# A change to a kernel

A Trainium2 kernel in Tile for eight cores. Each change is traced through the code before it is run; then its result is given, and at the end why.

## The inputs

From the reference program:

~~~python
D_MODEL = 1024
BATCH = 1
SEQ = 1024
DEPTH = 1
N_BRANCHES = 4
MIX_W = D_MODEL // 4
N_GROUPS = 4
GROUP_W = MIX_W // N_GROUPS
POOL_WINDOWS = (2, 4, 8, 16)
SHORT_CONV_K = 3
CONFORMER_CONV_K = 31
CHUNK = 128
COL_POOL = 0
COL_SCONV = MIX_W
COL_CONF = 4 * MIX_W
COL_GMLP = 6 * MIX_W
COL_GATE = 8 * MIX_W
IN_COLS = COL_GATE + N_BRANCHES * D_MODEL
MEM_LEN = 256
N_XA_HEADS = 4
XA_HEAD_DIM = D_MODEL // N_XA_HEADS
N_EXPERTS = 16
N_EXPERT_GROUPS = 4
EXPERTS_PER_GROUP = N_EXPERTS // N_EXPERT_GROUPS
GROUP_SCORE_TOPK = 2
TOP_K = 2
D_EXPERT = D_MODEL // 4
ALPHA = (2 * DEPTH) ** 0.25
BETA = (8 * DEPTH) ** -0.25
LN_EPS = 1e-5
kernel_name = 'hybrid_gated_pool_conv_gmlp_xattn_grouped_moe'
~~~

The reference program's inputs, by name, type and shape, before any split over the cores:

~~~text
x: bfloat16 [1, 1024, 1024]
mem: bfloat16 [1, 256, 1024]
w_in: bfloat16 [1, 1024, 6144]
b_gate: bfloat16 [1, 4096]
pool_w: bfloat16 [1, 4, 64, 64]
pool_scale: bfloat16 [1, 256]
sc_conv_w: bfloat16 [1, 3, 256]
cf_conv_w: bfloat16 [1, 31, 256]
cf_ln_g: bfloat16 [1, 256]
cf_ln_b: bfloat16 [1, 256]
gm_ln_g: bfloat16 [1, 256]
gm_ln_b: bfloat16 [1, 256]
gm_ws: bfloat16 [1, 4, 128, 128]
gm_bs: bfloat16 [1, 4, 128]
w_branch: bfloat16 [1, 4, 256, 1024]
w_out: bfloat16 [1, 1024, 1024]
ln1_g: bfloat16 [1, 1024]
ln1_b: bfloat16 [1, 1024]
xa_wq: bfloat16 [1, 1024, 1024]
xa_wkv: bfloat16 [1, 1024, 2048]
xa_wo: bfloat16 [1, 1024, 1024]
ln2_g: bfloat16 [1, 1024]
ln2_b: bfloat16 [1, 1024]
router_w: bfloat16 [1024, 16]
router_b: bfloat16 [16]
moe_w_gu: bfloat16 [1, 16, 1024, 512]
moe_w_down: bfloat16 [1, 16, 256, 1024]
ln3_g: bfloat16 [1, 1024]
ln3_b: bfloat16 [1, 1024]
~~~

## The kernel

This version passes the check below. Parts that the changes do not touch are left out, as marked.

~~~python
import numpy as np
from contextlib import ExitStack
import concourse.bass as bass
from concourse import mybir
from concourse.libnrt import PhysicalAddress, get_dma_mask_from_physical, logical_to_physical_core_id
from concourse.kernels.custom_comms.operand import DstId, remote_transfer
from concourse.replica_groups import get_hbm_peer
F32 = mybir.dt.float32
I32 = mybir.dt.int32
BF16 = mybir.dt.bfloat16
ACT = mybir.ActivationFunctionType
ALU = mybir.AluOpType
AX = mybir.AxisListType
POOL = mybir.EngineType.Pool
FB = [mybir.EngineType.PE, mybir.EngineType.DVE, mybir.EngineType.Activation, mybir.EngineType.SP]
NCORES = 8
TOK = 128
D = 1024
HALO = 32
TH = TOK + HALO
TP = TH + TOK
NE = 16
CAP = 48
EPS = 1e-5
ALPHA = 2.0 ** 0.25
BRS = 0.5 / ALPHA
GROUPS = [list(range(8))]
def input_shard_spec():
    return {}
def _tables():
# ... lines 31 to 43 left out
    iota = np.tile(np.arange(CAP, dtype=np.float32) - 128.0, (128, 1))
    low = np.tile((np.triu(np.ones((4, 4), np.float32)) * 2.0 ** -126).reshape(1, 16), (128, 1))
# ... lines 46 to 48 left out
def _phys(lg, slot):
    return logical_to_physical_core_id(lg, slot, trn_type="TRN2")
def kernel(tc, ins, outs):
    nc = tc.nc
    out = outs[0]
    V = nc.vector
# ... lines 55 to 59 left out
    def wview(ap):
        return ap.rearrange("(k p) n -> p k n", p=128)
    def after(dma, dep):
        tc.add_manual_dep(dma.ins, dep.ins.name,
                          mybir.DependencyInfo(mybir.DependencyClass.Sync, mybir.DependencyReason.DATA),
                          reason="load order")
    def pair_send(cc, sem, dst, src):
        for arm in tc.SwitchCoreId([POOL], n=128):
            peer = get_hbm_peer(arm.pa)
            cc.remote_dma_fused([remote_transfer(dst_ids=[DstId(rid=peer.peer_routing_id, pnc=peer.peer_pid)],
                                                 dma_engine_mask=peer.peer_dma_mask, remote_sem=sem.sem, src=src, dst=dst)])
        cc.wait_inc(sem, 16, acquire=[dst])
# ... lines 72 to 75 left out
    with (
        tc.sbuf_pool(name="const", bufs=1) as cp,
        tc.sbuf_pool(name="wts", bufs=1) as wp,
        tc.sbuf_pool(name="act", bufs=1) as ap,
# ... lines 80 to 83 left out
    ):
        def pst(shape, dt=F32):
            return ps.tile(shape, dt, tag="ps", name="ps")
        def pe_warm(n):
            p_ = pst([128, 512])
            for _ in range(n):
                nc.tensor.matmul(p_[:], lhsT=ident, rhs=xo[:, 0:512], start=True, stop=True)
        def pbk(n=512):
            return psb.tile([128, n], F32, tag="pb", name="pb")
# ... lines 93 to 95 left out
        xo = ap.tile([128, D], BF16, name="xo")
        xh = ep.tile([HALO, D], BF16, name="xh")
        xp = ep.tile([128, D], BF16, name="xp")
        per = cp.tile([128, 35], F32, name="per")
        cst = cp.tile([128, 272 + CAP], BF16, name="cst")
        vr1 = cp.tile([68, 128], BF16, name="vr1")
        bgr = cp.tile([16, 128], BF16, name="bgr")
        vr2 = cp.tile([10, 128], BF16, name="vr2")
        vr3 = cp.tile([32, 128], BF16, name="vr3")
        ident, tri, iota, low = cst[:, 0:128], cst[:, 128:256], cst[:, 256:256 + CAP], cst[:, 256 + CAP:272 + CAP]
        ws_in = cp.tile([128, 4, 128], BF16, name="ws_in")
        pw_in = cp.tile([128, 2, 64], BF16, name="pw_in")
        gmrow = cp.tile([1, 512], BF16, name="gmrow")
        memt = ep.tile([128, 2, D], BF16, name="memt")
        wk = ep.tile([128, 8, 128], BF16, name="wk")
        wv = ep.tile([128, 8, 128], BF16, name="wv")
        kvw = wview(ins["xa_wkv"][0])
        wout = wp.tile([128, 8, D], BF16, name="wout", tag="wout")
        wq = wp.tile([128, 8, D], BF16, name="wq", tag="wq")
        kv = ap.tile([128, 8, 512], BF16, name="kv")
        brP = ap.tile([128, 4, 2, 128], BF16, name="brP")
        mgR = ap.tile([128, 4, 128], BF16, name="mgR")
        l1b = cp.tile([128, 2, D], BF16, name="l1b")
        wbr = ep.tile([128, 4, 2, 512], BF16, name="wbr")
        def v128(ap_):
            return ap_.rearrange("(r c) -> r c", c=128)
        def load_in(c0, parts=1):
            t = ep.tile([128, 8, 512], BF16, name="w%d" % c0, tag="w%d" % c0)
            n = 8 // parts
            for q in range(parts):
                nc.sync.dma_start(out=t[:, q * n:q * n + n, :], in_=w_in[:, q * n:q * n + n, c0:c0 + 512])
            return t
        def load_gate(b, dep=None):
            t = ep.tile([128, 8, 512], BF16, name="wg%d" % b, tag=("wg0", "wg1", "w1024", "w1536")[b])
            d = nc.sync.dma_start(out=t[:], in_=w_in[:, :, bass.ds(half * 512 + (2048 + b * 1024), 512)])
            if dep is not None:
                after(d, dep)
            return t
        vpos = {"cf": 0, "sc": 62, "bg": 68, "cf_ln_g": 0, "cf_ln_b": 2, "pool_scale": 4, "gm_bs": 6,
                "ln1_g": 10, "ln1_b": 18, "ln2_g": 26, "ln2_b": 34}
        def vcol(nm, i):
            return vc2[:, vpos[nm] + i:vpos[nm] + i + 1]
        def scw(i):
            return scv[:, i:i + 1]
        def rstd_of(mv, eps):
            ve = sp.tile([128, 1], F32, tag="ve", name="ve")
            V.tensor_scalar(ve[:], mv[:, 1:2], eps, None, ALU.add)
            rs = sp.tile([128, 1], F32, tag="rs", name="rs")
            nc.gpsimd.tensor_tensor(rs[:], ve[:], mhalf[:], ALU.pow)
            return rs
        def std_of(mv):
            sd = sp.tile([128, 1], F32, tag="sd", name="sd")
            nc.scalar.activation(sd[:], mv[:, 1:2], ACT.Sqrt, bias=epsv[:])
            return sd
        def recip(sd):
            rs = sp.tile([128, 1], F32, tag="rs", name="rs")
            V.reciprocal(rs[:], sd[:])
            return rs
        def sqrt_table():
            nc.scalar.activation(warm5[:], epsv[0:1, :], ACT.Sqrt)
        cca = ctx.enter_context(ExitStack())
# ... lines 157 to 182 left out
        ones1 = cp.tile([1, 128], BF16, name="ones1")
        V.memset(ones1[:], 1.0)
        mhalf = cp.tile([128, 1], F32, name="mhalf")
        V.memset(mhalf[:], -0.5)
        epsv = cp.tile([128, 1], F32, name="epsv")
        V.memset(epsv[:], EPS / (ALPHA * ALPHA))
        warm5 = cp.tile([1, 1], F32, name="warm5")
        bd = cp.tile([128, 2, 128], BF16, name="bd")
        V.memset(bd[:], 0.0)
        warm = cp.tile([1, 1], F32, name="warm")
# ... lines 193 to 195 left out
        cfb = cp.tile([128, 62], BF16, name="cfb")
        nc.scalar.copy(cfb[:], vps[:, 0:62])
        vc1 = cp.tile([128, 68], F32, name="vc1")
        V.tensor_copy(vc1[:], vps[:])
        xT = ap.tile([128, 8, TP], BF16, name="xT")
        V.tensor_scalar(xh[:], xh[:], per[:HALO, 34:35], None, ALU.mult)
        for k in range(0, 8, 4):
# ... lines 203 to 207 left out
            if k:
                nc.scalar.copy(xT[:, k:k + 4, 0:TH], p1[:])
            else:
                V.tensor_copy(xT[:, k:k + 4, 0:TH], p1[:])
        diag = ep.tile([128, 62, 128], BF16, name="diag")
# ... lines 213 to 219 left out
        def proj2(wt, c, n=TH):
            p_ = pst([128, 2, n])
            for h in range(2):
                for k in range(8):
                    last_mm[0] = nc.tensor.matmul(p_[:, h, :], lhsT=wt[:, k, c + h * 128:c + h * 128 + 128],
                                                  rhs=xT[:, k, TH - n:TH], start=k == 0, stop=k == 7)
            return p_
# ... lines 227 to 237 left out
        th = ep.tile([128, 2, TH], F32, name="th")
        nc.scalar.activation(th[:], pb[:], ACT.Tanh, scale=0.5)
        z = ep.tile([128, 2, TH], BF16, name="z")
        V.scalar_tensor_tensor(z[:], th[:], 1.0, pa[:], ALU.add, ALU.mult)
# ... lines 242 to 252 left out
        uv = ep.tile([128, 512], F32, name="uv")
        nc.scalar.activation(uv[:], puv[:], ACT.Gelu_apprx_tanh)
        st2 = sp.tile([128, 6], F32, tag="st", name="st")
        mv2 = sp.tile([128, 2], F32, tag="mv", name="mv")
        V.bn_stats(st2[:], uv[:, 256:512])
        V.bn_aggr(mv2[:], st2[:])
        rs2 = rstd_of(mv2, EPS)
        pcg = proj2(w_s2, 256)
        got_s2 = last_mm[0]
        after(nc.sync.dma_start(out=wk[:], in_=kvw[:, :, bass.ds(pid * 128, 128)]), got_s2)
        after(nc.sync.dma_start(out=wv[:], in_=kvw[:, :, bass.ds(pid * 128 + 1024, 128)]), got_s2)
# ... lines 264 to 267 left out
        cg = ep.tile([128, 2, TH], F32, name="cg")
        nc.scalar.copy(cg[:], pcg[:])
        pbg = proj2(w_s2, 0, 128)
        bg = ep.tile([128, 2, 128], F32, name="bg")
        nc.scalar.copy(bg[:], pbg[:])
        pgb = pst([128, 512])
        nc.tensor.matmul(pgb[:], lhsT=ones1[:], rhs=gmrow[:], start=True, stop=True)
        gmb = ep.tile([128, 512], F32, name="gmb")
        nc.scalar.mul(gmb[:], pgb[:], BRS)
        wsm = ep.tile([128, 4, 128], BF16, name="wsm")
        wsT = ep.tile([128, 4, 128], BF16, name="wsT")
# ... lines 279 to 281 left out
        for g in range(4):
            nc.tensor.transpose(pw[:, g, :], wsm[:, g, :], ident)
        nc.scalar.copy(wsT[:], pw[:])
        vps2 = pst([128, 10], BF16)
        nc.tensor.transpose(vps2[:], vr2[:], ident[:10, :10])
        vc2 = cp.tile([128, 42], F32, name="vc2")
        V.tensor_copy(vc2[:, 0:10], vps2[:])
        halfv = cp.tile([128, 4], F32, name="halfv")
        V.tensor_scalar(halfv[:], vc2[:, 0:4], 0.5, None, ALU.mult)
        brv = cp.tile([128, 10], F32, name="brv")
        V.tensor_scalar(brv[:, 0:4], vc2[:, 0:4], 0.5 * BRS, None, ALU.mult)
        V.tensor_scalar(brv[:, 4:10], vc2[:, 4:10], BRS, None, ALU.mult)
        scv = cp.tile([128, 6], F32, name="scv")
# ... lines 295 to 297 left out
        hbg = cp.tile([128, 16], F32, name="hbg")
        V.tensor_scalar(hbg[:], vps3[:], 0.5, None, ALU.mult)
        vn = ep.tile([128, 256], F32, name="vn")
        vb = ep.tile([128, 256], BF16, name="vb")
# ... lines 302 to 305 left out
        for k in range(8):
            nc.tensor.transpose(pp_[:, k, :], xp[:, bass.ts(k, 128)], ident)
        nc.scalar.copy(xT[:, :, TH:TP], pp_[:])
        brT = ep.tile([128, 4, 2, 128], BF16, name="brT")
        st = sp.tile([128, 6], F32, tag="st", name="st")
        mv = sp.tile([128, 2], F32, tag="mv", name="mv")
        V.bn_stats(st[:], pcv[:])
        V.bn_aggr(mv[:], st[:])
        rs = rstd_of(mv, 4.0 * EPS)
        cn = ep.tile([128, 256], BF16, name="cn")
        V.tensor_scalar(cn[:], pcv[:], mv[:, 0:1], rs[:], ALU.subtract, ALU.mult)
        pxs = proj2(w_s1, 256)
        pz = proj2(w_s1, 0)
        wgt.append(load_gate(2, last_mm[0]))
        cx = ep.tile([128, 2, TH], F32, name="cx")
        V.tensor_tensor(cx[:], cg[:], pxs[:], ALU.mult)
        zp = ep.tile([128, 2, TH], F32, name="zp")
        nc.scalar.copy(zp[:], pz[:])
        psv = pst([128, 256])
        for g in range(4):
            nc.tensor.matmul(psv[:, g * 64:(g + 1) * 64], lhsT=wsT[:, g, :], rhs=vb[:, g * 64:(g + 1) * 64],
                             start=True, stop=True)
        dt_ = ep.tile([128, 256], BF16, name="dt_")
# ... lines 329 to 331 left out
        pct = psb.tile([128, 2, 128], BF16, tag="pb", name="pct")
        for h in range(2):
            nc.tensor.transpose(pct[:, h, :], cn[:, h * 128:(h + 1) * 128], ident)
        for h in range(2):
            yh = es.tile([128, 128], F32, tag="yh", name="yh")
            tn = es.tile([128, 128], F32, tag="tn", name="tn")
            nc.scalar.activation(tn[:], pct[:, h, :], ACT.Tanh, scale=halfv[:, h:h + 1], bias=halfv[:, 2 + h:3 + h])
            V.tensor_scalar(yh[:], pct[:, h, :], brv[:, h:h + 1], brv[:, 2 + h:3 + h], ALU.mult, ALU.add)
            V.scalar_tensor_tensor(brT[:, 2, h, :], tn[:], 1.0, yh[:], ALU.add, ALU.mult)
        pdt = psb.tile([128, 2, 128], BF16, tag="pb", name="pdt")
        for h in range(2):
            nc.tensor.transpose(pdt[:, h, :], dt_[:, h * 128:(h + 1) * 128], ident)
        nc.scalar.copy(brT[:, 3, :, :], pdt[:])
        for g in range(4):
            o = (g % 2) * 64
            nc.gpsimd.tensor_copy(bd[o:o + 64, g // 2, o:o + 64], pw_in[o:o + 64, g // 2, :])
        acc = ep.tile([128, 2, 128], F32, name="acc")
        for h in range(2):
            V.tensor_scalar(acc[:, h], cx[:, h, 30:158], scw(0 + h), None, ALU.mult)
            V.scalar_tensor_tensor(acc[:, h], cx[:, h, 31:159], scw(2 + h), acc[:, h], ALU.mult, ALU.add)
            V.scalar_tensor_tensor(acc[:, h], cx[:, h, 32:160], scw(4 + h), acc[:, h], ALU.mult, ALU.add)
        nc.gpsimd.tensor_tensor(brT[:, 1], acc[:], bg[:], ALU.mult)
        s2 = ep.tile([128, 2, TH], F32, name="s2")
        s4 = ep.tile([128, 2, TH], F32, name="s4")
        s8 = ep.tile([128, TH], F32, name="s8")
        S = ep.tile([128, 2, 128], F32, name="S")
        pl = ep.tile([128, 2, 128], BF16, name="pl")
        V.tensor_tensor(s2[:, :, 1:TH], zp[:, :, 1:TH], zp[:, :, 0:TH - 1], ALU.add)
        nc.scalar.copy(S[0:64, 0, :], s2[0:64, 0, 32:160])
        V.tensor_tensor(s4[:, :, 3:TH], s2[:, :, 3:TH], s2[:, :, 1:TH - 2], ALU.add)
        nc.scalar.copy(S[64:128, 0, :], s4[64:128, 0, 32:160])
        V.tensor_tensor(s8[:, 7:TH], s4[:, 1, 7:TH], s4[:, 1, 3:TH - 4], ALU.add)
        nc.scalar.copy(S[0:64, 1, :], s8[0:64, 32:160])
        V.tensor_tensor(S[64:128, 1, :], s8[64:128, 32:160], s8[64:128, 24:152], ALU.add)
        perv = per[:, 0:34].rearrange("p (h t) -> p h t", h=2)
        V.tensor_tensor(S[:, :, 0:16], S[:, :, 0:16], perv[:, :, 0:16], ALU.mult)
        pa_ = pst([128, 2, 128])
        for h in range(2):
            V.scalar_tensor_tensor(pl[:, h], S[:, h], per[:, h * 17 + 16:h * 17 + 17], zp[:, h, 32:160], ALU.mult, ALU.subtract)
        gts = []
        def gate(b, mid=None):
            wg = wgt[b]
            gt = ep.tile([128, 4, 256], F32, name="gt%d" % b)
            gts.append(gt)
            for jj in range(0, 4, 2):
                pg = pst([128, 2, 256])
                for j in range(2):
                    c = (jj + j) * 128
                    for k in range(8):
                        mm = nc.tensor.matmul(pg[:, j, :], lhsT=wg[:, k, c:c + 128], rhs=xT[:, k, HALO:TP],
                                              start=k == 0, stop=k == 7)
                for j in range(2):
                    i = b * 4 + jj + j
                    nc.scalar.activation(gt[:, jj + j, :], pg[:, j, :], ACT.Tanh, scale=0.5, bias=hbg[:, i:i + 1])
                if mid is not None and jj == 0:
                    mid()
            return mm
        macc = [ep.tile([128, 4, 128], F32, name="macc%d" % s) for s in range(2)]
        mgO = ap.tile([128, 4, 128], BF16, name="mgO")
        mgP = ap.tile([128, 4, 128], BF16, name="mgP")
        def term(b, s, j0=0, nj=4):
            br, mg = ((brT, mgO), (brP, mgP))[s]
            js = slice(j0, j0 + nj)
            pt = pst([128, nj, 128])
            for j in range(nj):
                c = (j0 + j) * 128
                for k in range(2):
                    nc.tensor.matmul(pt[:, j, :], lhsT=wbr[:, b, k, c:c + 128], rhs=br[:, b, k, :], start=k == 0, stop=k == 1)
            gsl = gts[b][:, js, s * 128:(s + 1) * 128]
            if b == 0:
                V.scalar_tensor_tensor(macc[s][:, js], gsl, 1.0, pt[:], ALU.add, ALU.mult)
            else:
                tm = es.tile([128, 4, 128], F32, tag="tm", name="tm", bufs=3)
                V.scalar_tensor_tensor(tm[:, 0:nj], gsl, 1.0, pt[:], ALU.add, ALU.mult)
                if b < 3:
                    nc.gpsimd.tensor_tensor(macc[s][:, js], macc[s][:, js], tm[:, 0:nj], ALU.add)
                else:
                    return lambda eng: eng.tensor_tensor(mg[:, js], macc[s][:, js], tm[:, 0:nj], ALU.add)
        memT = ep.tile([128, 8, 256], BF16, name="memT")
        def mem_t(a):
            for k in range(0, 8, 4):
                pm = psb.tile([128, 4, 128], BF16, tag="pb", name="pm")
                for j in range(4):
                    nc.tensor.transpose(pm[:, j, :], memt[:, a, bass.ts(k + j, 128)], ident)
                nc.scalar.copy(memT[:, k:k + 4, a * 128:(a + 1) * 128], pm[:])
        g0 = gate(0, lambda: mem_t(0))
        mem_t(1)
        def pool_out():
            for h in range(2):
                nc.tensor.matmul(pa_[:, h, :], lhsT=bd[:, h, :], rhs=pl[:, h, :], start=True, stop=True)
            for h in range(2):
                nc.scalar.activation(brT[:, 0, h, :], pa_[:, h, :], ACT.Identity, scale=brv[:, 4 + h:5 + h])
        g1 = gate(1, pool_out)
        pair_send(cc, s_br, brP[:], brT[:])
        for b in range(4):
            after(nc.sync.dma_start(out=wbr[:, b], in_=ins["w_branch"][0][b].rearrange("(k p) n -> p k n", p=128)[:, :, bass.ds(half * 512, 512)]), g0)
        wgt.append(load_gate(3, g0))
        kvs = ep.tile([128, 512], BF16, name="kvs")
        pk = pbk(256)
        for k in range(8):
            nc.tensor.matmul(pk[:], lhsT=wk[:, k, :], rhs=memT[:, k, :], start=k == 0, stop=k == 7)
        V.tensor_copy(kvs[:, 0:256], pk[:])
        pv = psb.tile([128, 2, 128], F32, tag="pb", name="pv")
        for a in range(2):
            for k in range(8):
                nc.tensor.matmul(pv[:, a, :], lhsT=memT[:, k, a * 128:(a + 1) * 128], rhs=wv[:, k, :], start=k == 0, stop=k == 7)
        V.tensor_copy(kvs[:, 256:512], pv[:].rearrange("p a c -> p (a c)"))
        cc.remote_dma_broadcast_einops(kv[:], kvs[:], remote_sem=s_kv, repeat="R p f -> S p R f")
        cc.wait_inc(s_kv, 16, acquire=[kv[:]])
        vps4 = pst([128, 32], BF16)
        nc.tensor.transpose(vps4[:], vr3[:], ident[:32, :32])
        V.tensor_copy(vc2[:, 10:42], vps4[:])
        wov = ins["w_out"][0].rearrange("(k p) n -> p k n", p=128)
        wqv, wov2 = wview(ins["xa_wq"][0]), wview(ins["xa_wo"][0])
        after(nc.sync.dma_start(out=wout[:, 0:4, :], in_=wov[:, bass.ds(half * 4, 4), :]), g1)
        after(nc.sync.dma_start(out=wout[:, 4:8, :], in_=wov[:, bass.ds(((pid + 1) % 2) * 4, 4), :]), g1)
        term(0, 0)
        g2 = gate(2)
        after(nc.sync.dma_start(out=wq[:, :, 0:512], in_=wqv[:, :, 0:512]), g2)
        term(0, 1)
        term(1, 0)
        term(1, 1)
        def mid3():
            term(2, 1)
            term(2, 0)
            for s_ in (1, 0):
                term(3, s_, 0, 2)(nc.gpsimd)
        gate(3, mid3)
        warm2 = cp.tile([1, 1], F32, name="warm2")
        nc.scalar.activation(warm2[:], gts[3][0:1, 3, 0:1], ACT.Exp, scale=0.0)
        last = [term(3, s_, 2, 2) for s_ in (1, 0)]
        for add in last:
            add(V)
        pair_send(cc, s_mg, mgR[:], mgP[:])
        cca.close()
        pb1 = [pbk(), pbk()]
        for n in range(2):
            sl = slice(n * 512, (n + 1) * 512)
            nc.tensor.matmul(pb1[n][:], lhsT=ident, rhs=xo[:, sl], start=True, stop=False)
        for k0 in (0, 2):
            for n in range(2):
                sl = slice(n * 512, (n + 1) * 512)
                for k in range(k0, k0 + 2):
                    own_mg = nc.tensor.matmul(pb1[n][:], lhsT=mgO[:, k, :], rhs=wout[:, k, sl], start=False, stop=False)
        after(nc.sync.dma_start(out=wq[:, :, 512:1024], in_=wqv[:, :, 512:1024]), own_mg)
        for n in range(2):
            sl = slice(n * 512, (n + 1) * 512)
            for k in range(4):
                nc.tensor.matmul(pb1[n][:], lhsT=mgR[:, k, :], rhs=wout[:, 4 + k, sl], start=False, stop=k == 3)
        pe_warm(8)
        early.close()
        lp = ctx.enter_context(tc.sbuf_pool(name="late", bufs=1, reuse_waits="tile"))
        wo = lp.tile([128, 8, D], BF16, name="wo", tag="wo")
        wgu = lp.tile([128, 2, 8, 512], BF16, name="wgu")
        wdn = lp.tile([128, 2, 2, D], BF16, name="wdn")
        rw = lp.tile([128, 8, NE], BF16, name="rw")
        rb = lp.tile([1, NE], BF16, name="rb")
        l2b = lp.tile([128, 2, D], BF16, name="l2b")
        l3b = lp.tile([128, 2, D], BF16, name="l3b")
        gu_d = ins["moe_w_gu"][0]
        dn_d = ins["moe_w_down"][0]
        for i, nm in enumerate(("ln1_g", "ln1_b")):
            nc.sync.dma_start(out=l1b[:, i, :], in_=ins[nm][0].partition_broadcast(128))
        nc.sync.dma_start(out=wo[:], in_=wov2)
        nc.sync.dma_start(out=rw[:], in_=wview(ins["router_w"]))
        nc.sync.dma_start(out=rb[:], in_=ins["router_b"].rearrange("(a n) -> a n", a=1))
        for i, nm in enumerate(("ln2_g", "ln2_b")):
            nc.sync.dma_start(out=l2b[:, i, :], in_=ins[nm][0].partition_broadcast(128))
        for e in range(2):
            nc.sync.dma_start(out=wgu[:, e], in_=gu_d[bass.ds(pid * 2 + e, 1), :, :].rearrange("e (k p) n -> p (e k) n", p=128))
        nc.sync.dma_start(out=wdn[:], in_=dn_d[bass.ds(pid * 2, 2), :, :].rearrange("e (k p) n -> p e k n", p=128))
        for i, nm in enumerate(("ln3_g", "ln3_b")):
            nc.sync.dma_start(out=l3b[:, i, :], in_=ins[nm][0].partition_broadcast(128))
        def ln_stats(pb_, eps):
            st = sp.tile([128, 2, 6], F32, tag="lst", name="lst")
            for n in range(2):
                V.bn_stats(st[:, n, :], pb_[n][:])
            mv = sp.tile([128, 2], F32, tag="mv", name="mv")
            V.bn_aggr(mv[:], st[:].rearrange("p a b -> p (a b)"))
            rs = rstd_of(mv, eps)
            nb = sp.tile([128, 1], F32, tag="nb", name="nb")
            V.scalar_tensor_tensor(nb[:], mv[:, 0:1], -1.0, rs[:], ALU.mult, ALU.mult)
            return mv, rs, nb
        def norm_act(o, pb_, n, ln):
            sl = slice(n * 512, (n + 1) * 512)
            nc.scalar.activation(o[:, sl], pb_[n][:], ACT.Identity, scale=ln[1][:], bias=ln[2][:])
        def norm_quarters(o, pb_, ln):
            for j in range(2):
                sl = slice(j * 256, (j + 1) * 256)
                V.tensor_scalar(o[:, 512 + j * 256:768 + j * 256], pb_[1][:, sl], ln[0][:, 0:1], ln[1][:], ALU.subtract, ALU.mult)
                nc.scalar.activation(o[:, sl], pb_[0][:, sl], ACT.Identity, scale=ln[1][:], bias=ln[2][:])
        KORD = (4, 5, 0, 1, 6, 7, 2, 3)
        ln1 = ln_stats(pb1, EPS / (ALPHA * ALPHA))
        x1n = lp.tile([128, D], BF16, name="x1n")
        norm_quarters(x1n, pb1, ln1)
        x1T = lp.tile([128, 8, 128], BF16, name="x1T")
        for q in range(4):
            p_ = pst([128, 2, 128], BF16)
            for j in range(2):
                nc.tensor.transpose(p_[:, j, :], x1n[:, bass.ts(KORD[2 * q + j], 128)], ident)
            for j in range(2):
                k = KORD[2 * q + j]
                if k < 3:
                    nc.scalar.activation(x1T[:, k, :], p_[:, j, :], ACT.Identity, scale=vcol("ln1_g", k), bias=vcol("ln1_b", k))
                else:
                    V.tensor_scalar(x1T[:, k, :], p_[:, j, :], vcol("ln1_g", k), vcol("ln1_b", k), ALU.mult, ALU.add)
        x1f = lp.tile([128, D], F32, name="x1f")
        x1hi = lp.tile([128, D], BF16, name="x1hi")
        x1lo = lp.tile([128, D], BF16, name="x1lo")
        for n in range(2):
            norm_act(x1f, pb1, n, ln1)
        for n in range(2):
            sl = slice(n * 512, (n + 1) * 512)
            nc.gpsimd.tensor_tensor(x1f[:, sl], x1f[:, sl], l1b[:, 0, sl], ALU.mult)
        for n in range(2):
            sl = slice(n * 512, (n + 1) * 512)
            nc.gpsimd.tensor_copy(x1hi[:, sl], x1f[:, sl])
            nc.gpsimd.tensor_tensor(x1lo[:, sl], x1f[:, sl], x1hi[:, sl], ALU.subtract)
        onec = lp.tile([128, 1], BF16, name="onec")
        nc.gpsimd.memset(onec[:], 1.0)
        onesf = lp.tile([1, 128], F32, name="onesf")
        nc.gpsimd.memset(onesf[:], 1.0)
        rwf = lp.tile([128, 8, NE], F32, name="rwf")
        nc.gpsimd.tensor_copy(rwf[:], rw[:])
        rwg = lp.tile([128, 8, NE], F32, name="rwg")
        o = vpos["ln2_g"]
        nc.gpsimd.tensor_tensor(rwg[:], rwf[:], vc2[:, o:o + 8].rearrange("p (k o) -> p k o", o=1).to_broadcast([128, 8, NE]), ALU.mult)
        rwh = lp.tile([128, 8, NE], BF16, name="rwh")
        rwl = lp.tile([128, 8, NE], BF16, name="rwl")
        nc.gpsimd.tensor_copy(rwh[:], rwg[:])
        nc.gpsimd.tensor_tensor(rwl[:], rwg[:], rwh[:], ALU.subtract)
        qT = lp.tile([128, 8, 128], BF16, name="qT")
        psc = {}
        nmx = sp.tile([128, 4], F32, tag="nmx", name="nmx")
        ssum = sp.tile([128, 4], F32, tag="ssum", name="ssum")
        rsum = sp.tile([128, 4], F32, tag="rsum", name="rsum")
        ex = lp.tile([128, 4, 256], BF16, name="ex")
        PT = lp.tile([128, 8, 128], BF16, name="PT")
        oT = lp.tile([128, 8, 128], BF16, name="oT")
        KQ = (4, 5, 0, 6, 1, 7, 2, 3)
        def q_(h):
            pq = pst([128, 2, 128])
            for j in range(2):
                c = (2 * h + j) * 128
                for k in KQ:
                    nc.tensor.matmul(pq[:, j, :], lhsT=wq[:, k, c:c + 128], rhs=x1T[:, k, :], start=k == KQ[0], stop=k == KQ[-1])
            V.tensor_scalar(qT[:, 2 * h:2 * h + 2, :], pq[:], 1.0 / 16.0, None, ALU.mult)
        def s_(h):
            hs = slice(h, h + 1)
            psc[h] = pbk(256)
            for j in range(2):
                nc.tensor.matmul(psc[h][:], lhsT=qT[:, 2 * h + j, :], rhs=kv[:, 2 * h + j, 0:256], start=j == 0, stop=j == 1)
            V.tensor_reduce(nmx[:, hs], psc[h][:], AX.X, ALU.max, negate=True)
            nc.scalar.activation(ex[:, h, :], psc[h][:], ACT.Exp, bias=nmx[:, hs], accum_out=ssum[:, hs])
        def sm_(h):
            hs = slice(h, h + 1)
            V.reciprocal(rsum[:, hs], ssum[:, hs])
            V.tensor_scalar(ex[:, h, :], ex[:, h, :], rsum[:, hs], 1.0 / ALPHA, ALU.mult, ALU.mult)
        def t_(h):
            pp = pst([128, 2, 128], BF16)
            for a in range(2):
                nc.tensor.transpose(pp[:, a, :], ex[:, h, a * 128:(a + 1) * 128], ident)
            nc.scalar.copy(PT[:, 2 * h:2 * h + 2, :], pp[:])
        def o_(h):
            po = pst([128, 2, 128])
            for j in range(2):
                for a in range(2):
                    nc.tensor.matmul(po[:, j, :], lhsT=kv[:, 2 * h + j, 256 + a * 128:384 + a * 128],
                                     rhs=PT[:, 2 * h + a, :], start=a == 0, stop=a == 1)
            V.tensor_copy(oT[:, 2 * h:2 * h + 2, :], po[:])
        pb2 = []
        def resid(n):
            sl = slice(n * 512, (n + 1) * 512)
            pb2.append(pbk())
            nc.tensor.matmul(pb2[n][:], lhsT=ones1[:], rhs=l1b[0:1, 1, sl], start=True, stop=False)
            nc.tensor.matmul(pb2[n][:], lhsT=ident, rhs=x1hi[:, sl], start=False, stop=False)
            nc.tensor.matmul(pb2[n][:], lhsT=ident, rhs=x1lo[:, sl], start=False, stop=False)
        q_(0)
        q_(1)
        s_(0)
        q_(2)
        s_(1)
        sm_(0)
        q_(3)
        s_(2)
        sm_(1)
        pe_warm(1)
        t_(0)
        s_(3)
        sm_(2)
        pe_warm(2)
        t_(1)
        o_(0)
        t_(2)
        o_(1)
        sm_(3)
        resid(0)
        t_(3)
        warm4 = cp.tile([1, 1], F32, name="warm4")
        nc.scalar.activation(warm4[:], ssum[0:1, 3:4], ACT.Sigmoid)
        o_(2)
        resid(1)
        prb = pst([1, NE])
        for k in range(8):
            nc.tensor.matmul(prb[:], lhsT=vcol("ln2_b", k), rhs=rwf[:, k, :], start=k == 0, stop=k == 7)
        crow = lp.tile([1, NE], F32, name="crow")
        V.tensor_tensor(crow[:], prb[:], rb[:], ALU.add)
        o_(3)
        for n in range(2):
            sl = slice(n * 512, (n + 1) * 512)
            for k in range(8):
                nc.tensor.matmul(pb2[n][:], lhsT=oT[:, k, :], rhs=wo[:, k, sl], start=False, stop=k == 7)
        pe_warm(8)
        identf = lp.tile([128, 128], F32, name="identf")
        nc.gpsimd.tensor_copy(identf[:], ident)
        ln2 = ln_stats(pb2, EPS / (ALPHA * ALPHA))
        x2f = lp.tile([128, D], F32, name="x2f")
        norm_quarters(x2f, pb2, ln2)
        x2n = lp.tile([128, D], BF16, name="x2n")
        for n in range(2):
            nc.gpsimd.tensor_copy(x2n[:, n * 512:(n + 1) * 512], x2f[:, n * 512:(n + 1) * 512])
        xhi = lp.tile([128, 8, 128], BF16, name="xhi")
        xlo = lp.tile([128, 8, 128], BF16, name="xlo")
        plg = pst([128, NE])
        nc.tensor.matmul(plg[:], lhsT=onesf[:], rhs=crow[:], start=True, stop=False)
        pT = [(pst([128, 256]) if q < 2 else pbk(256))[:].rearrange("p (k t) -> p k t", k=2) for q in range(4)]
        for i, k in enumerate(KORD):
            nc.tensor.transpose(pT[i // 2][:, i % 2, :], x2f[:, bass.ts(k, 128)], identf[:])
        for q in range(4):
            nc.scalar.copy(xhi[:, 2 * q:2 * q + 2, :], pT[q])
            V.tensor_tensor(xlo[:, 2 * q:2 * q + 2, :], pT[q], xhi[:, 2 * q:2 * q + 2, :], ALU.subtract)
        for i, k in enumerate(KORD):
            for r_ in (rwh, rwl):
                nc.tensor.matmul(plg[:], lhsT=xhi[:, i, :], rhs=r_[:, k, :], start=False, stop=False)
        for i, k in enumerate(KORD):
            nc.tensor.matmul(plg[:], lhsT=xlo[:, i, :], rhs=rwh[:, k, :], start=False, stop=i == 7)
        pe_warm(8)
        x2b = lp.tile([128, D], BF16, name="x2b")
        for n in range(2):
            sl = slice(n * 512, (n + 1) * 512)
            nc.gpsimd.tensor_tensor(x2b[:, sl], x2f[:, sl], l2b[:, 0, sl], ALU.mult)
        sc = lp.tile([128, 4, 4], F32, name="sc")
        nc.scalar.activation(sc[:].rearrange("p g e -> p (g e)"), plg[:], ACT.Sigmoid)
        warm3 = cp.tile([1, 1], F32, name="warm3")
        nc.scalar.activation(warm3[:], sc[0:1, 0, 0:1], ACT.Silu)
        def rank(v, g, name):
            d_ = lp.tile([128, g, 4, 4], F32, name="d" + name)
            t_ = lp.tile([128, g, 4, 4], F32, name="t" + name)
            r_ = lp.tile([128, g, 4], F32, name="r" + name)
            V.tensor_tensor(d_[:], v.rearrange("p g (o j) -> p g o j", o=1).to_broadcast([128, g, 4, 4]),
                            v.rearrange("p g (i o) -> p g i o", o=1).to_broadcast([128, g, 4, 4]), ALU.subtract)
            lw = low.rearrange("p (o i j) -> p o i j", o=1, i=4).to_broadcast([128, g, 4, 4])
            V.tensor_tensor(t_[:], d_[:], lw, ALU.is_ge)
            V.tensor_reduce(r_[:], t_[:], AX.X, ALU.add)
            return r_
        rk = rank(sc[:], 4, "e")
        top = lp.tile([128, 4, 4], F32, name="top")
        nc.gpsimd.tensor_scalar(top[:], rk[:], 1.5, None, ALU.is_lt)
        vals = lp.tile([128, 4, 4], F32, name="vals")
        V.scalar_tensor_tensor(vals[:], rk[:], 1.5, sc[:], ALU.is_lt, ALU.mult)
        gs = lp.tile([128, 1, 4], F32, name="gs")
        V.tensor_reduce(gs[:, 0, :], vals[:], AX.X, ALU.add)
        gr = rank(gs[:], 1, "g")
        first = gr[:, 0, :].rearrange("p (g o) -> p g o", o=1).to_broadcast([128, 4, 4])
        sel = lp.tile([128, NE], BF16, name="sel")
        V.scalar_tensor_tensor(sel[:].rearrange("p (g e) -> p g e", g=4), first, 0.5, top[:], ALU.is_lt, ALU.mult)
        ppos = pbk(NE)
        nc.tensor.matmul(ppos[:], lhsT=tri, rhs=sel[:], start=True, stop=True)
        pcnt = pbk(NE)
        nc.tensor.matmul(pcnt[0:1, :], lhsT=onec[:], rhs=sel[:], start=True, stop=True)
        pf = [None, None]
        cols = [slice(h * 512 + q * 256, h * 512 + q * 256 + 256) for q in range(2) for h in range(2)]
        def pf_init(q):
            pf[q] = [pbk(256) for _ in range(2)]
            for h in range(2):
                nc.tensor.matmul(pf[q][h][:], lhsT=ones1[:], rhs=l2b[0:1, 1, cols[q * 2 + h]], start=True, stop=False)
                nc.tensor.matmul(pf[q][h][:], lhsT=ident, rhs=x2b[:, cols[q * 2 + h]], start=False, stop=False)
        pf_init(0)
        S1 = [lp.tile([128, 8, CAP], BF16, name="S1%d" % e) for e in range(2)]
        pposv = ppos[:].rearrange("p (c e o) -> p e c o", e=2, o=1)
        def slots(e):
            V.tensor_tensor(S1[e][:], iota.rearrange("p (o j) -> p o j", o=1).to_broadcast([128, 8, CAP]),
                            pposv[:, e].to_broadcast([128, 8, CAP]), ALU.is_equal)
        xs = [lp.tile([128, 2, 8, 4, CAP], BF16, name="xs%d" % e) for e in range(2)]
        xr = [lp.tile([128, 2, 8, 4, CAP], BF16, name="xr%d" % e) for e in range(2)]
        yr = lp.tile([128, 8192], BF16, name="yr", tag="wo")
        yrv = [yr[:, 0:4096].rearrange("p (r c) -> p r c", r=8), yr[:, 4096:6144].rearrange("p (r c) -> p r c", r=8),
               yr[:, 6144:8192].rearrange("p (r c) -> p r c", r=8)]
        allo = wp.tile([128, 4, 7, 256], BF16, name="allo", tag="wq")
        ccb = ctx.enter_context(ExitStack())
        cc = ccb.enter_context(tc.collective(replica_groups=GROUPS, sems=11,
                                             shared_outs=[xr[0][:], xr[1][:], yr[:], allo[:]]))
        s_x, s_y, s_o = cc.sems[0:4], cc.sems[4:7], cc.sems[7:11]
        def dispatch(e, k, pool):
            kh, k4 = k // 4, k % 4
            p_ = pool()
            pv_ = p_[:, 0:8 * CAP].rearrange("p (s c) -> p s c", s=8)
            nc.tensor.matmul(pv_, lhsT=x2n[:, bass.ts(k, 128)], rhs=S1[e][:], start=True, stop=True)
            if k % 2:
                nc.scalar.activation(xs[e][:, kh, :, k4, :], pv_, ACT.Identity, scale=vcol("ln2_g", k), bias=vcol("ln2_b", k))
            else:
                V.tensor_scalar(xs[e][:, kh, :, k4, :], pv_, vcol("ln2_g", k), vcol("ln2_b", k), ALU.mult, ALU.add)
            if k4 == 3:
                sem = s_x[e * 2 + kh]
                cc.remote_dma_broadcast_einops(xr[e][:, kh].rearrange("p r k c -> p r (k c)"),
                                               xs[e][:, kh].rearrange("p s k c -> p s (k c)"),
                                               remote_sem=sem, rearrange="R p S f -> S p R f")
                cc.wait_inc(sem, 16, acquire=[xr[e][:, kh]])
        def full():
            return pst([128, 512])
        cmax = lp.tile([1, 1], F32, name="cmax")
        flag = lp.tile([1, 1], I32, name="flag")
        cu = lp.tile([128, 4, 4], F32, name="cu")
        cuf = cu[:].rearrange("p g e -> p (g e)")
        csum = sp.tile([128, 1], F32, tag="cs", name="cs")
        comb = lp.tile([128, NE], F32, name="comb")
        V.scalar_tensor_tensor(cu[:], first, 0.5, vals[:], ALU.is_lt, ALU.mult)
        V.tensor_reduce(csum[:], cuf, AX.X, ALU.add)
        V.reciprocal(csum[:], csum[:])
        nc.gpsimd.tensor_scalar(comb[:], cuf, csum[:], 1.0 / ALPHA, ALU.mult, ALU.mult)
        ovw = lp.tile([128, NE], F32, name="ovw")
        slots(0)
        for k in range(4):
            dispatch(0, k, full)
        slots(1)
        V.tensor_reduce(cmax[:], pcnt[0:1, :], AX.X, ALU.max)
        V.scalar_tensor_tensor(ovw[:], ppos[:], float(CAP - 128), comb[:], ALU.is_ge, ALU.mult)
        for k in range(4, 8):
            dispatch(0, k, full)
        pf_init(1)
        combv = comb[:].rearrange("p (c e o) -> p e c o", e=2, o=1)
        G0 = lp.tile([128, 2, 8, 2, 64], BF16, name="G0")
        G = lp.tile([128, 2, 8, 128], BF16, name="G")
        nc.gpsimd.memset(G0[:], 0.0)
        for e in range(2):
            nc.gpsimd.tensor_tensor(G0[:, e, :, :, 0:CAP], S1[e][:].rearrange("p c (o j) -> p c o j", o=1).to_broadcast([128, 8, 2, CAP]),
                                    combv[:, e].rearrange("p c (o q) -> p c o q", o=1).to_broadcast([128, 8, 2, CAP]), ALU.mult)
        ysd = wp.tile([128, 8192], BF16, name="ysd", tag="wout")
        def g_transpose(e):
            for c in range(0, 8, 4):
                pgt = pst([128, 4, 128], BF16)
                for j in range(4):
                    nc.tensor.transpose(pgt[:, j, :], G0[:, e, c + j].rearrange("p h j -> p (h j)"), ident)
                nc.scalar.copy(G[:, e, c:c + 4, :], pgt[:])
        hT = lp.tile([128, 2, 2, 8, 64], BF16, name="hT")
        nc.gpsimd.memset(hT[:], 0.0)
        ysv = [ysd[:, 0:4096].rearrange("p (r c) -> p r c", r=8), ysd[:, 4096:6144].rearrange("p (r c) -> p r c", r=8),
               ysd[:, 6144:8192].rearrange("p (r c) -> p r c", r=8)]
        def y_send(i):
            cc.remote_dma_broadcast_einops(yrv[i], ysv[i], remote_sem=s_y[i], rearrange="R p S f -> S p R f")
            cc.wait_inc(s_y[i], 16, acquire=[yrv[i]])
        def combine(e, q, src, c0=0, c1=8):
            for c in range(c0, c1):
                for h in range(2):
                    hs = slice(h * 64, h * 64 + 64)
                    nc.tensor.matmul(pf[q][h][:], lhsT=G[hs, e, c, :], rhs=src[hs, c, :], start=False, stop=e == 1 and c == 7)
        for e in range(2):
# ... lines 789 to 792 left out
            for f in range(2):
# ... lines 794 to 804 left out
                sg = sp.tile([128, 8, CAP], F32, tag="sg", name="sg")
# ... lines 806 to 808 left out
            if e == 0:
                V.tensor_scalar(flag[:], cmax[:], float(CAP), None, ALU.is_gt)
                for r_ in range(8):
# ... lines 812 to 816 left out
                    if r_ % 2:
                        V.tensor_copy(ysv[0][:, r_, :], p_[:])
                    else:
                        nc.scalar.copy(ysv[0][:, r_, :], p_[:])
                y_send(0)
            else:
                combine(0, 0, yrv[0][:, :, 0:256], 0, 4)
                for q in range(2):
                    for r_, nr, eng in ((0, 2, 0), (2, 2, 1), (4, 2, 0), (6, 1, 1), (7, 1, 0)):
# ... lines 826 to 832 left out
                        if eng:
                            V.tensor_copy(ysv[1 + q][:, r_:r_ + nr, :], p_[:])
                        else:
                            nc.scalar.copy(ysv[1 + q][:, r_:r_ + nr, :], p_[:])
                    y_send(1 + q)
                combine(0, 0, yrv[0][:, :, 0:256], 4, 8)
                combine(0, 1, yrv[0][:, :, 256:512])
        st = sp.tile([128, 4, 6], F32, tag="lst3", name="lst3", bufs=1)
        def stats(q):
            for h in range(2):
                V.bn_stats(st[:, q * 2 + h, :], pf[q][h][:])
        sqrt_table()
        for q in range(2):
            if q:
# ... lines 847 to 851 left out
        with tc.If(over > 0):
            x2T = x1hi[:].rearrange("p (k t) -> p k t", k=8)
            acc, hfT = x1f, x1lo[:, 0:256].rearrange("p (f t) -> p f t", f=2)
            sgf = sp.tile([128, 256], F32, tag="sgf", name="sgf", bufs=1)
            hf = sp.tile([128, 256], BF16, tag="hf", name="hf", bufs=1)
# ... lines 857 to 859 left out
            for k in range(8):
                p_ = pst([128, 128], BF16)
                nc.tensor.transpose(p_[:], x2n[:, bass.ts(k, 128)], ident)
                V.tensor_scalar(x2T[:, k, :], p_[:], vcol("ln2_g", k), vcol("ln2_b", k), ALU.mult, ALU.add)
            for e in range(NE):
# ... lines 865 to 883 left out
            stats(0)
            sqrt_table()
        stats(1)
        mv = sp.tile([128, 2], F32, tag="mv", name="mv")
        V.bn_aggr(mv[:], st[:].rearrange("p a b -> p (a b)"))
        sd = std_of(mv)
        x3g = lp.tile([128, D], F32, name="x3g")
        of = lp.tile([128, D], BF16, name="of")
        def shift(n):
            V.scalar_tensor_tensor(x3g[:, cols[n]], pf[n // 2][n % 2][:], mv[:, 0:1], l3b[:, 0, cols[n]], ALU.subtract, ALU.mult)
        def scale(n):
            V.scalar_tensor_tensor(of[:, cols[n]], x3g[:, cols[n]], rs[:], l3b[:, 1, cols[n]], ALU.mult, ALU.add)
        shift(0)
        rs = recip(sd)
        scale(0)
        shift(1)
        scale(1)
        shift(2)
        scale(2)
        shift(3)
        scale(3)
        for arm in tc.SwitchCoreId([POOL], n=512):
            rank_ = arm.logical % 8
            slot = arm.node_id_4
            base = arm.logical - rank_
            if rank_:
                to = _phys(base, slot)
                pa = PhysicalAddress.from_phys(to)
                for n in range(4):
                    cc.remote_dma_fused([remote_transfer(
                        dst_ids=[DstId(rid=pa.rid, pnc=pa.pnc)],
                        dma_engine_mask=get_dma_mask_from_physical(arm.pa.phys, to), remote_sem=s_o[n].sem,
                        src=of[:, cols[n]], dst=allo[:, n, rank_ - 1, :])])
            else:
                m = sum(bin(get_dma_mask_from_physical(_phys(base + r_, slot), arm.pa.phys)).count("1")
                        for r_ in range(1, 8))
# ... lines 920 to 922 left out
            def own(n):
                nc.sync.dma_start(out=out[0][0:128, cols[n]], in_=of[:, cols[n]])
            def other(n):
                nc.sync.dma_start(out=out[0][128:1024, cols[n]].rearrange("(r p) f -> p r f", p=128), in_=allo[:, n])
# ... lines 927 to 935 left out
~~~

## The check

Each version is built for the chip and then run in the instruction-level simulator with its race detector on. The run must end, and the outputs must be finite and agree with the reference within bounds. A version can fail by a data race, a semaphore race, a deadlock, NaN or inf, wrong values, a read of memory that it has not written, or a refusal by the build. The simulator fills memory that was never written with NaN and refuses most reads of bytes that still belong to an earlier tile. Tile gives a tile its slot at its first write; tiles of one tag take their slots in the order in which the code first writes them, while other ready work may be reordered; a deadlock over slots is found when the kernel is built.

## Change 1, to the kernel above

~~~diff
--- before.py
+++ after.py
@@ -457,8 +457,7 @@
             for s_ in (1, 0):
                 term(3, s_, 0, 2)(nc.gpsimd)
         gate(3, mid3)
-        warm2 = cp.tile([1, 1], F32, name="warm2")
-        nc.scalar.activation(warm2[:], gts[3][0:1, 3, 0:1], ACT.Exp, scale=0.0)
+        sqrt_table()
         last = [term(3, s_, 2, 2) for s_ in (1, 0)]
         for add in last:
             add(V)
@@ -502,15 +501,16 @@
         nc.sync.dma_start(out=wdn[:], in_=dn_d[bass.ds(pid * 2, 2), :, :].rearrange("e (k p) n -> p e k n", p=128))
         for i, nm in enumerate(("ln3_g", "ln3_b")):
             nc.sync.dma_start(out=l3b[:, i, :], in_=ins[nm][0].partition_broadcast(128))
-        def ln_stats(pb_, eps):
+        def ln_stats(pb_):
             st = sp.tile([128, 2, 6], F32, tag="lst", name="lst")
             for n in range(2):
                 V.bn_stats(st[:, n, :], pb_[n][:])
             mv = sp.tile([128, 2], F32, tag="mv", name="mv")
             V.bn_aggr(mv[:], st[:].rearrange("p a b -> p (a b)"))
-            rs = rstd_of(mv, eps)
+            sd = std_of(mv)
+            rs = recip(sd)
             nb = sp.tile([128, 1], F32, tag="nb", name="nb")
-            V.scalar_tensor_tensor(nb[:], mv[:, 0:1], -1.0, rs[:], ALU.mult, ALU.mult)
+            V.scalar_tensor_tensor(nb[:], mv[:, 0:1], -1.0, sd[:], ALU.mult, ALU.divide)
             return mv, rs, nb
         def norm_act(o, pb_, n, ln):
             sl = slice(n * 512, (n + 1) * 512)
@@ -521,7 +521,7 @@
                 V.tensor_scalar(o[:, 512 + j * 256:768 + j * 256], pb_[1][:, sl], ln[0][:, 0:1], ln[1][:], ALU.subtract, ALU.mult)
                 nc.scalar.activation(o[:, sl], pb_[0][:, sl], ACT.Identity, scale=ln[1][:], bias=ln[2][:])
         KORD = (4, 5, 0, 1, 6, 7, 2, 3)
-        ln1 = ln_stats(pb1, EPS / (ALPHA * ALPHA))
+        ln1 = ln_stats(pb1)
         x1n = lp.tile([128, D], BF16, name="x1n")
         norm_quarters(x1n, pb1, ln1)
         x1T = lp.tile([128, 8, 128], BF16, name="x1T")
@@ -535,6 +535,8 @@
                     nc.scalar.activation(x1T[:, k, :], p_[:, j, :], ACT.Identity, scale=vcol("ln1_g", k), bias=vcol("ln1_b", k))
                 else:
                     V.tensor_scalar(x1T[:, k, :], p_[:, j, :], vcol("ln1_g", k), vcol("ln1_b", k), ALU.mult, ALU.add)
+        warm2 = cp.tile([1, 1], F32, name="warm2")
+        nc.scalar.activation(warm2[:], x1T[0:1, 2, 0:1], ACT.Exp, scale=0.0)
         x1f = lp.tile([128, D], F32, name="x1f")
         x1hi = lp.tile([128, D], BF16, name="x1hi")
         x1lo = lp.tile([128, D], BF16, name="x1lo")
@@ -627,8 +629,7 @@
         sm_(3)
         resid(0)
         t_(3)
-        warm4 = cp.tile([1, 1], F32, name="warm4")
-        nc.scalar.activation(warm4[:], ssum[0:1, 3:4], ACT.Sigmoid)
+        sqrt_table()
         o_(2)
         resid(1)
         prb = pst([1, NE])
@@ -644,12 +645,9 @@
         pe_warm(8)
         identf = lp.tile([128, 128], F32, name="identf")
         nc.gpsimd.tensor_copy(identf[:], ident)
-        ln2 = ln_stats(pb2, EPS / (ALPHA * ALPHA))
+        ln2 = ln_stats(pb2)
         x2f = lp.tile([128, D], F32, name="x2f")
         norm_quarters(x2f, pb2, ln2)
-        x2n = lp.tile([128, D], BF16, name="x2n")
-        for n in range(2):
-            nc.gpsimd.tensor_copy(x2n[:, n * 512:(n + 1) * 512], x2f[:, n * 512:(n + 1) * 512])
         xhi = lp.tile([128, 8, 128], BF16, name="xhi")
         xlo = lp.tile([128, 8, 128], BF16, name="xlo")
         plg = pst([128, NE])
@@ -658,8 +656,16 @@
         for i, k in enumerate(KORD):
             nc.tensor.transpose(pT[i // 2][:, i % 2, :], x2f[:, bass.ts(k, 128)], identf[:])
         for q in range(4):
-            nc.scalar.copy(xhi[:, 2 * q:2 * q + 2, :], pT[q])
+            if q < 3:
+                nc.scalar.copy(xhi[:, 2 * q:2 * q + 2, :], pT[q])
+            else:
+                nc.gpsimd.tensor_copy(xhi[:, 2 * q:2 * q + 2, :], pT[q])
             V.tensor_tensor(xlo[:, 2 * q:2 * q + 2, :], pT[q], xhi[:, 2 * q:2 * q + 2, :], ALU.subtract)
+        warm4 = cp.tile([1, 1], F32, name="warm4")
+        nc.scalar.activation(warm4[:], xhi[0:1, 5, 0:1], ACT.Sigmoid)
+        x2n = lp.tile([128, D], BF16, name="x2n")
+        for n in range(2):
+            nc.gpsimd.tensor_copy(x2n[:, n * 512:(n + 1) * 512], x2f[:, n * 512:(n + 1) * 512])
         for i, k in enumerate(KORD):
             for r_ in (rwh, rwl):
                 nc.tensor.matmul(plg[:], lhsT=xhi[:, i, :], rhs=r_[:, k, :], start=False, stop=False)
~~~

### Trace

1. The hunks, in order.
- Hunk 1 (after `gate(3, mid3)`): the `warm2` Exp preload becomes `sqrt_table()`, which writes `warm5` [1,1] from `epsv[0:1, :]`.
- Hunk 2 (`ln_stats`): the `eps` parameter goes; `rstd_of(mv, eps)` on Pool becomes `std_of(mv)` on ScalarE (tag `sd`) and `recip(sd)` on VectorE (tag `rs`); `nb` becomes mean times -1.0 divided by `sd`.
- Hunk 3: the `ln1` call loses its second argument.
- Hunk 4: `warm2` moves after the `x1T` loop and reads `x1T[0:1, 2, 0:1]`.
- Hunk 5: the `warm4` Sigmoid preload becomes `sqrt_table()`.
- Hunk 6: the `ln2` call likewise; the `x2n` copies leave this place.
- Hunk 7: the `xhi` copy for q = 3 goes to `nc.gpsimd.tensor_copy` with source `pT[q]`; `warm4` reads `xhi[0:1, 5, 0:1]`; the `x2n` copies come back after it.

2. Hunk 1. `warm5` is allocated near `epsv`, and `epsv` is filled by `V.memset(epsv[:], EPS / (ALPHA * ALPHA))`, both long before. `sqrt_table` is also called in the last part of the kernel, so one tile is written several times on ScalarE; nothing reads it. The old `warm2` read `gts[3]`, which tied the preload to the last gate; the new one has no such tie. Can an early Sqrt preload spoil a later Tanh? The skill page on ScalarE says that a pass of the compiler back end puts a load before every activation that needs one, so the position costs time only.

3. Hunk 2, epsilon. Both old calls passed `EPS / (ALPHA * ALPHA)`. `std_of` uses `bias=epsv[:]`, which holds that same value, [128,1] per partition. The result is sqrt(var + eps), and `recip` gives 1/sd. Same number as `pow(-0.5)` up to the Sqrt table's error, and the final layer norm uses this very path.

4. `nb`: (mean * -1.0) / sd. Operands are `mv[:, 0:1]` and `sd[:]`, both [128,1] fp32 in SBUF, starting at partition 0, on VectorE. Is `ALU.divide` legal as the second operation of `scalar_tensor_tensor`? The Trainium skill does not list the ALU operations by instruction; the VectorE page names hardware divide steps (`DIV_START`/`DIVIDE`) for Reciprocal. In order of operands, op1 takes the first result on the left and in1 on the right, which gives -mean/sd, the wanted sign. No printed line shows a refusal here; some uncertainty stays.

5. Slots of `sd` and `rs` in `sp`. `sd` comes twice here and once at the end. Its readers, `recip` and `nb`, are traced before the next `sd`. `rs` for `ln1` lives until the second `norm_act(x1f, pb1, n, ln1)`; the next `rs` is written in `ln_stats(pb2)`, which needs `pb2`, which needs `x1hi` from `x1f`. The wait thus runs forward with no cycle. `nb` and `mv` keep their old order.

6. Hunk 4. `x1T[:, 2, :]` is index 6 of `KORD` = (4,5,0,1,6,7,2,3), so q = 3, j = 0, and k = 2 < 3 takes the ScalarE branch. It is written before `warm2` reads it. `scale=0.0` with finite bf16 gives exp(0). `warm2` itself has no reader. The name `warm2` is now made in `cp` after the early pool closed, and `cp` is a separate pool that stays open, as `warm4` and `warm3` show.

7. Hunk 5. `sqrt_table()` falls after `t_(3)`, whose `ex[:, 3]` depends on the last Exp. It has no data tie to the Exp in `s_(3)`, though reordering would again cost a table load only. `ssum` loses one reader, and `sm_(3)` still reads it.

8. Hunk 6. Who reads `x2n` first? `dispatch` does, through `lhsT=x2n[:, bass.ts(k, 128)]`, and the overflow branch. Both are far below the new place of the copies, and `x2b` reads `x2f`, not `x2n`. The move therefore leaves every reader after its writer.

9. Hunk 7, the q = 3 copy. `pT = [(pst([128, 256]) if q < 2 else pbk(256))[:].rearrange(...)]`. For q = 3 the tile comes from `pbk`, that is `psb.tile([128, n], F32, tag="pb", name="pb")`. Where does `psb` live? Its pool line is among the left-out ones, so the uses decide: `nc.tensor.transpose(pT[i // 2][:, i % 2, :], x2f[...], identf[:])` writes it from TensorE, and matmuls write other `pb` tiles. The skill page on PSUM says TensorE's only output path is PSUM. So `pT[3]` is in PSUM.

10. The new line is `nc.gpsimd.tensor_copy(xhi[:, 2 * q:2 * q + 2, :], pT[q])` with q = 3: output `xhi[:, 6:8, :]` in SBUF, input 128 x 2 x 128 fp32 in PSUM. The same page states that GpSimd cannot access PSUM, and that any GpSimd operation with a PSUM operand fails the back end's verifier ("GPSIMD Instructions cannot access PSUM"). Does any line reroute it? The engine is named explicitly, not `nc.any`, so the engine choice is not left to the scheduler. Every other Pool instruction in the printed kernel, such as `nc.gpsimd.tensor_scalar(comb[:], cuf, ...)` or `nc.gpsimd.tensor_copy(identf[:], ident)`, has SBUF operands only; `plg`, `ppos` and `pcnt` are read by ScalarE or VectorE. The loop reaches q = 3 on every build.

11. The rest of hunk 7. `warm4` reads `xhi[0:1, 5, 0:1]`, which is in `xhi[:, 4:6]`, the q = 2 copy on ScalarE, written before. `xlo` for q = 3 reads `pT[3]` and `xhi[:, 6:8]` after the copy by tracked dependency. The `plg` matmuls read all eight slices of `xhi` afterwards. No order is lost.

12. Weighing. The table moves, the epsilon, the slots and the `x2n` move hold by the lines quoted; `ALU.divide` is a small unknown that would also end at the build. The GpSimd read of a PSUM tile is met on every schedule and before any simulation, so the forecast is that the build refuses the kernel at the q = 3 copy.

Verdict before the run: the build refuses it (chance of passing: 3 in 100).

### Result

The version was refused by the build.

~~~text
ValueError: I-1513 (InstTensorCopy): ins[0], tensor 'pb_1498', is in PSUM, which the Pool engine (nc.gpsimd) cannot read or write, and the compiler refuses it. Issue this instruction on nc.vector or nc.scalar, or give it a tensor in SBUF
~~~

## Trying a fix

Step 10 found it: `pb_1498` is `pT[3]`, the `ins[0]` of the Pool copy at q = 3. The copy must run on an engine that reads PSUM; VectorE still relieves ScalarE of it, as the change intended. No other printed Pool instruction takes a PSUM operand.

~~~diff
--- before.py
+++ after.py
@@ -660,5 +660,5 @@
                 nc.scalar.copy(xhi[:, 2 * q:2 * q + 2, :], pT[q])
             else:
-                nc.gpsimd.tensor_copy(xhi[:, 2 * q:2 * q + 2, :], pT[q])
+                V.tensor_copy(xhi[:, 2 * q:2 * q + 2, :], pT[q])
             V.tensor_tensor(xlo[:, 2 * q:2 * q + 2, :], pT[q], xhi[:, 2 * q:2 * q + 2, :], ALU.subtract)
         warm4 = cp.tile([1, 1], F32, name="warm4")
~~~

VectorE already reads `pT[q]` for `xlo`, so it can read the same tile for the copy, and Tile orders the copy before the subtraction. No tile or slot is added. What remains is what the refusal hid: `ALU.divide` in `nb`, the slots of `sd`, and the accuracy of Sqrt before the router. The layer norms keep the same epsilon, so a pass is likely. Chance of passing: 87 in 100.

The patched version stopped with an error in the simulator.

~~~text
concourse.bass_interp.WorkerFailure: Worker process crashed during simulation: 4 (exit code 1)
Worker 4 raised NotImplementedError: DVE TensorScalarPtr out=[dt.float32@nb_1223_set:[[1, 128], [1, 1]]] in=[dt.float32@mv_1217_set:[[2, 128], [1, 1]], -1, dt.float32@sd_1219_set:[[1, 128], [1, 1]]] op0=AluOpType.mult reverse0=False op1=AluOpType.divide reverse1=False apply_transpose=False is_tensor_scalar_addr=False is_scalar_tensor_tensor=True is_tensor_tensor_scan=False negate_second_output=False  update:S[DVE_88]++1 layer=timed_kernel: divide has no VectorE implementation on trn2 (neuron-cc rejects it); use GpSimd
~~~

### A second try, on top of the first

The first fault is gone: the build accepted the kernel, and the simulator now stops at one that it hid. The message names `nb_1223_set`, with inputs `mv_1217_set`, the immediate -1 and `sd_1219_set`, `op0` mult and `op1` divide. That is the `nb` line of `ln_stats`, which the change turned from a product with `rs` into a quotient by `sd`. VectorE has no divide on trn2, so the uncertainty left open in step 4 is settled against the line. A repair that stays on VectorE has to supply -mean/sd from operations that VectorE has. `recip(sd)` just above already holds 1/sd in `rs`, so a multiply by `rs[:]` gives it. GpSimd, which the message offers, would put Pool back into statistics that the change took off it. No other printed line uses `ALU.divide`.

~~~diff
--- before.py
+++ after.py
@@ -511,5 +511,5 @@
             rs = recip(sd)
             nb = sp.tile([128, 1], F32, tag="nb", name="nb")
-            V.scalar_tensor_tensor(nb[:], mv[:, 0:1], -1.0, sd[:], ALU.mult, ALU.divide)
+            V.scalar_tensor_tensor(nb[:], mv[:, 0:1], -1.0, rs[:], ALU.mult, ALU.mult)
             return mv, rs, nb
         def norm_act(o, pb_, n, ln):
~~~

The new line is the one that the passing kernel had, with the same shapes and operations, and `rs` is written by `recip` before it. The statistics stay on ScalarE and VectorE. No tile is added; `sd` loses a reader, and `rs` is read by the later normalisation as before. What the stop may still hide is a difference in routing from the Sqrt path; it looks unlikely. Chance of passing: 91 in 100.

The patched version passed the check.

The pass confirms both patches together: the second run had shown that the copy on VectorE gets past the Pool refusal, and the last one that the multiply removes the divide error. They cure both faults. Given up are the copy on Pool and the quotient by `sd`; the Sqrt path, the moved preloads and the later `x2n` copies stay. The patched version was not run on a chip.

## Why change 1 failed

Two rules decide the case. GpSimd has no access to PSUM, as the skill page on PSUM states; before the change `nc.scalar.copy` did all four copies, and ScalarE may read PSUM. `ALU.divide` has no VectorE implementation on trn2, and neuron-cc rejects it there, as the second run's message states; before the change `nb` was a product with `rs`, so no divide was asked of it.

On a chip. The build refuses this version, so no program exists and nothing reaches a chip.

The trace in hindsight. The forecast was right, by the right cause. Steps 9 and 10 decided it: they inferred from its uses where the tile of `pT[3]` lies, since the pool line of `psb` is left out, and the message confirms the inference.

Steps 4 and 12 left `ALU.divide` as a small unknown. The second run settled it against the change: with the copy mended, `nb` stopped the run. Step 12's "would also end at the build" was wrong for this check: its build let the divide through and the simulator stopped on it, though the message adds that neuron-cc rejects it. Step 4's sign and value, -mean/sd, were right, and the product with `rs` supplies them.

The patched version keeps the moved preloads, the Sqrt path for the deviation and the later `x2n` copies, which steps 2, 3, 6, 7 and 8 accepted.

To carry over. When an instruction is moved to `nc.gpsimd`, trace each operand back to the pool that made it, through lists and helpers such as `pT` and `pbk`: a PSUM operand is refused by the build. When an operation is new to an engine, as `ALU.divide` was here to VectorE, ask whether that engine has it at all; a first refusal can hide that second fault.
